# A change to a kernel

A Trainium2 kernel in Tile. Each change is traced through the code before it is run; then its result is given, and at the end why.

## The inputs

From the reference program:

~~~python
D_MODEL = 1024
BATCH = 1
SEQ = 512
DEPTH = 1
D_RNN = 512
RNN_BLOCKS = 8
RNN_BLOCK_DIM = D_RNN // RNN_BLOCKS
CONV_WIDTH = 4
LRU_C = 8.0
N_HEADS = 8
N_KV = 2
HPG = N_HEADS // N_KV
HEAD_DIM = 64
D_ATTN = N_HEADS * HEAD_DIM
D_MIX = D_RNN + D_ATTN
KV_W = N_KV * HEAD_DIM
CMP_LEN = 32
CMP_STRIDE = 16
CMP_HIDDEN = 256
SLC_BLK = 64
SLC_TOPN = 16
WIN = 512
WIN_Q_BLK = 128
SLC_Q_BLK = 64
FORCE_SCORE = 1.0e4
ROPE_THETA = 500000.0
ROPE_DIM = HEAD_DIM // 4
D_FF = -(-8 * D_MODEL // (3 * 256)) * 256
EPS = 1e-6
IN_SIZES = (D_RNN, D_RNN, D_ATTN, KV_W, KV_W, KV_W, KV_W, KV_W, KV_W, 3 * N_HEADS)
D_IN = sum(IN_SIZES)
SPLIT_POINTS = tuple(int(v) for v in np.cumsum(IN_SIZES)[:-1])
kernel_name = "hymba_rglru_nsa_hybrid"
~~~

The reference program's inputs, by name, type and shape:

~~~text
x: float32 [1, 512, 1024]
positions: int32 [1, 512]
attn_norm_w: float32 [1, 1024]
w_in: float32 [1, 1024, 2328]
conv_w: float32 [1, 4, 512]
conv_b: float32 [1, 512]
gate_a_w: float32 [1, 8, 64, 64]
gate_a_b: float32 [1, 512]
gate_x_w: float32 [1, 8, 64, 64]
gate_x_b: float32 [1, 512]
lru_lambda: float32 [1, 512]
q_norm_w: float32 [1, 64]
k_norm_w: float32 [1, 64]
cmp_pos: float32 [1, 32, 64]
cmp_k_w1: float32 [1, 2048, 256]
cmp_k_w2: float32 [1, 256, 64]
cmp_v_w1: float32 [1, 2048, 256]
cmp_v_w2: float32 [1, 256, 64]
rnn_out_norm_w: float32 [1, 512]
attn_out_norm_w: float32 [1, 512]
w_out: float32 [1, 1024, 1024]
ffn_norm_w: float32 [1, 1024]
w_gate: float32 [1, 1024, 2816]
w_up: float32 [1, 1024, 2816]
w_down: float32 [1, 2816, 1024]
~~~

## The kernel

This version passes the check below. Parts that the changes do not touch are left out, as marked.

~~~python
import math
from contextlib import ExitStack
import numpy as np
import concourse.bass as bass
import concourse.tile as tile
from concourse import mybir
from concourse._compat import with_exitstack
from concourse.masks import make_identity
F32 = mybir.dt.float32
F32R = mybir.dt.float32r
BF16 = mybir.dt.bfloat16
I32 = mybir.dt.int32
# ... lines 13 to 15 left out
PSUM = bass.MemoryType.PSUM
P = 128
T = 512
D = 1024
DF = 2816
NT = T // P
KC = D // P
HD = 64
NCMP = 31
CST = 16
CLEN = 32
HID = 256
EPS = 1e-6
NEG = -1.0e30
INV_FREQ = [float(v) for v in np.power(np.float64(500000.0), -np.arange(8) * 2.0 / 16.0).astype(np.float32)]
GELU_C0 = math.sqrt(2.0 / math.pi)
GELU_C1 = GELU_C0 * 0.044715
TWO_PI = 2.0 * math.pi
R_ANW, R_CW, R_CB, R_GA, R_GX, R_LAM, R_RW, R_AW, R_POS = 0, 8, 24, 28, 32, 36, 40, 44, 48
N_ROWS = 64
def _split(v, bits):
    m, e = math.frexp(v)
    return math.ldexp(round(m * (1 << bits)), e - bits)
@with_exitstack
def hybrid_layer(ctx, tc, x, pos, pack, w_in, gate_a, gate_x, qnw, knw, ck1, ck2, cv1, cv2, w_out, fnw, w_gate, w_up, w_down, out):
    nc = tc.nc
    V, S, G, PE = nc.vector, nc.scalar, nc.gpsimd, nc.tensor
# ... lines 43 to 63 stand in the diff
        mm(o, l[0], r[0], start, False)
        mm(o, l[0], r[1], False, False)
        mm(o, l[1], r[0], False, stop)
    def tp(o, i, n=P):
        PE.transpose(o, i, ident[:n, :n])
    def lo_of(o, full, hi):
        V.tensor_tensor(out=o, in0=full, in1=f(hi), op=ALU.subtract)
    def weights(src, a, b):
        raw = wst.tile([P, 1024], F32, tag="raw", bufs=3, name=nm("raw"))
        rv = raw[:, : a * b].rearrange("p (a b) -> p a b", a=a)
        if isinstance(src, list):
            for i, sv in enumerate(src):
                nc.sync.dma_start(out=rv[i * 64 : (i + 1) * 64], in_=sv)
        else:
            nc.sync.dma_start(out=rv, in_=src)
        hi = wst.tile([P, 1024], F32R, tag="whi", name=nm("whi"))
        lo = wst.tile([P, 1024], F32R, tag="wlo", name=nm("wlo"))
        S.copy(hi[:, : a * b], raw[:, : a * b])
        lo_of(lo[:, : a * b], raw[:, : a * b], hi[:, : a * b])
        return [tuple(t[:, : a * b].rearrange("p (a b) -> p a b", a=a)[:, i] for t in (hi, lo)) for i in range(a)]
# ... lines 84 to 91 stand in the diff
    V.tensor_copy(ident_b, ident)
    ones = cst.tile([P, P], F32, name="ones")
    V.memset(ones, 1.0)
    nhalf = cst.tile([P, 16], F32, name="nhalf")
    V.memset(nhalf, -0.5)
    mask_d = cst.tile([P, P], BF16, name="mask_d")
    G.memset(mask_d, 0.0)
    G.affine_select(out=mask_d, in_=mask_d, pattern=[[-1, P]], compare_op=ALU.is_ge, fill=NEG, base=0, channel_multiplier=1)
# ... lines 100 to 106 stand in the diff
    def col(r):
        return par[:, r : r + 1]
    def rsqrt(dst, src, n, w):
        ms = small([P, 16], "ms")[: src.shape[0], :w]
        V.tensor_scalar(ms, src, 1.0 / n, EPS, ALU.mult, ALU.add)
        G.tensor_tensor(out=dst, in0=ms, in1=nhalf[: src.shape[0], :w], op=ALU.pow)
    hTh = per.tile([P, KC, T], F32R, tag="hTh", name="hTh")
# ... lines 114 to 160 stand in the diff
    sb = cst.tile([P, 4], F32, name="sp_b")
    sc_ = cst.tile([P, 4], F32, name="sp_c")
    sd = cst.tile([P, 4], F32, name="sp_d")
    V.tensor_scalar(sb, lam, -1.0, None, ALU.mult)
    V.tensor_tensor(out=sa, in0=lam, in1=sb, op=ALU.max)
    S.activation(sa, sa, AF.Tanh, scale=1.0 / 32.0)
    V.tensor_scalar(sc_, sa, 1.0, None, ALU.add)
    V.reciprocal(sc_, sc_)
    V.tensor_scalar(sa, sa, -1.0, 1.0, ALU.mult, ALU.add)
    V.tensor_tensor(out=sa, in0=sa, in1=sc_, op=ALU.mult)
    for _ in range(4):
        V.tensor_tensor(out=sa, in0=sa, in1=sa, op=ALU.mult)
    V.tensor_scalar(sc_, sa, 2.0, None, ALU.add)
    V.reciprocal(sc_, sc_)
    V.tensor_tensor(out=sa, in0=sa, in1=sc_, op=ALU.mult)
    V.tensor_tensor(out=sc_, in0=sa, in1=sa, op=ALU.mult)
    V.tensor_scalar(sd, sc_, 1.0 / 17.0, 1.0 / 15.0, ALU.mult, ALU.add)
    for j in (13, 11, 9, 7, 5, 3, 1):
        V.tensor_tensor(out=sd, in0=sd, in1=sc_, op=ALU.mult)
        V.tensor_scalar(sd, sd, 1.0 / j, None, ALU.add)
    V.tensor_tensor(out=sd, in0=sd, in1=sa, op=ALU.mult)
    V.tensor_scalar(sb, sb, 0.0, None, ALU.max)
    V.scalar_tensor_tensor(out=sb, in0=sd, scalar=2.0, in1=sb, op0=ALU.mult, op1=ALU.add)
    V.tensor_scalar(sp2, sb, 2.0, None, ALU.mult)
    sp2n = cst.tile([P, 4], F32, name="sp2n")
    V.tensor_scalar(sp2n, sb, -4.0, None, ALU.mult)
    hb = cst.tile([P, 8], F32, name="hb")
    V.tensor_scalar(hb, par[:, R_GA : R_GA + 8], 0.5, None, ALU.mult)
    rwn = cst.tile([P, 4], F32, name="rwn")
    V.tensor_scalar(rwn, par[:, R_RW : R_RW + 4], -0.5, None, ALU.mult)
    gwr = wst.tile([P, 8, P], F32, tag="raw", bufs=3, name="gwr")
    G.memset(gwr, 0.0)
    for j, gsrc in enumerate((gate_a, gate_x)):
# ... lines 194 to 209 stand in the diff
            s = 3 - k
            V.scalar_tensor_tensor(out=c[:, s:], in0=xr[:, : T - s], scalar=col(R_CW + 4 * k + m), in1=c[:, s:], op0=ALU.mult, op1=ALU.add)
        h, l = b2("xch", F32R), b2("xcl", F32R)
# ... lines 213 to 313 stand in the diff
    nc.gpsimd.dma_start(out=kw, in_=knw.to_broadcast([P, HD]))
    V.tensor_scalar(qw, qw, 0.125, None, ALU.mult)
    def normrope(raw, wv, t0, nt, rows=P):
        nh = raw.shape[1]
        sq = b2("sq")[:rows, : nh * HD].rearrange("p (h d) -> p h d", d=HD)
        G.tensor_tensor(out=sq, in0=raw, in1=raw, op=ALU.mult)
        ss = small([P, 8], "ssh")[:rows, :nh]
        V.tensor_reduce(out=ss, in_=sq, axis=AX.X, op=ALU.add)
        rs = small([P, 8], "rsh")[:rows, :nh]
        rsqrt(rs, ss, HD, nh)
        V.tensor_tensor(out=raw, in0=raw, in1=rs.unsqueeze(2).to_broadcast([rows, nh, HD]), op=ALU.mult)
        G.tensor_tensor(out=raw, in0=raw, in1=wv[:rows].unsqueeze(1).to_broadcast([rows, nh, HD]), op=ALU.mult)
        hh = nh // nt
        xa = small([P, 8, 16], "rpa", bufs=2)[:rows, :nh]
        xb = small([P, 8, 16], "rpb", bufs=2)[:rows, :nh]
        for t in range(nt):
            r = raw[:, t * hh : (t + 1) * hh]
            ct = cos16[:rows, t0 + t].rearrange("p a b -> p (a b)").unsqueeze(1).to_broadcast([rows, hh, 16])
            st = [sin16[:rows, t0 + t, j].unsqueeze(1).to_broadcast([rows, hh, 8]) for j in range(2)]
            a_, b_ = xa[:, t * hh : (t + 1) * hh], xb[:, t * hh : (t + 1) * hh]
            V.tensor_tensor(out=a_, in0=r[:, :, 0:16], in1=ct, op=ALU.mult)
# ... lines 335 to 342 stand in the diff
                k = 2 * kk + a
                for t in range(NT):
                    mm3(acc[t][:, :n], hT(k, t * P, (t + 1) * P), ws[a], k == 0, k == KC - 1)
        return acc
    def dup(ap, nh):
        return ap.unsqueeze(2).to_broadcast([ap.shape[0], nh, 2, HD])
    def split_v(src, rt, t, br):
# ... lines 350 to 369 stand in the diff
        g = g2[t][:, 0:256].rearrange("p (j h d) -> p j h d", j=2, d=HD)
        S.activation(kraw[t // 2][:, t % 2, 2:4], g[:, 0], AF.Copy, scale=rt)
        split_v(g[:, 1], rt, t, 1)
        gt = cst.tile([P, 2, 4, 3], F32, name=f"gates{t}")
        rh = small([P, 1], "rh")
        V.tensor_scalar(rh, rt, 0.5, None, ALU.mult)
        gtf = gt.rearrange("p a b c -> p (a b c)")
# ... lines 377 to 411 stand in the diff
            G.memset(kt[:, 504:544], 0.0)
            S.copy(kt[0:64, 0:512], pt[0:64, :])
            S.copy(kt[64:128, 0:511], pt[64:128, 1:512])
            kts.append(kt)
# ... lines 416 to 441 stand in the diff
    for j in range(2):
# ... lines 443 to 449 stand in the diff
            a = b2("a").rearrange("p (l g c) -> p l g c", l=8, g=2)
            for g in range(2):
                src = cmp_in[j][g][:, 16 * u : 16 * u + 512].rearrange("p (c l s) -> p l s c", l=8, s=2) if False else None
                kt = cmp_in[j][g]
                src = kt[:, 16 * u * 0 : 512 + 0].rearrange("p (c l s) -> p l s c", c=CLEN, s=2)[:, :, 0, :] if u == 0 else \
                    kt[:, 16:528].rearrange("p (c l s) -> p l s c", c=CLEN, s=2)[:, :, 0, :]
                V.tensor_tensor(out=a[:, :, g], in0=src, in1=posT[:, 8 * u : 8 * u + 8].unsqueeze(2).to_broadcast([P, 8, CLEN]), op=ALU.add)
# ... lines 457 to 459 left out
        for kk in range(4):
            ws = weights(w1[kk * 512 : (kk + 1) * 512].rearrange("(a p) n -> p a n", p=P), 4, HID)
            for i in range(4):
                l = 4 * kk + i
                u, o = divmod(l, 8)
                st = (ah[u][:, o * 64 : (o + 1) * 64], al[u][:, o * 64 : (o + 1) * 64])
                mm3(ph[:64, :HID], st, ws[i], l == 0, l == 15)
        hz = b2("hz")[:64, :HID]
        hu = b2("hu")[:64, :HID]
        S.copy(hz, ph[:64, :HID])
        G.tensor_tensor(out=hu, in0=hz, in1=hz, op=ALU.mult)
        G.tensor_scalar(hu, hu, GELU_C1, GELU_C0, ALU.mult, ALU.add)
# ... lines 472 to 483 stand in the diff
            kr = small([64, 1, HD], "kr", bufs=1)
            S.copy(kr.rearrange("p a b -> p (a b)"), po[:64, :HD])
            normrope(kr, kw, 4, 1, rows=64)
            kd2 = small([64, 2, 2, HD], "kd2", F32R, bufs=1)
# ... lines 488 to 494 stand in the diff
        else:
            for g in range(2):
                rows = slice(g * CLEN, (g + 1) * CLEN)
# ... lines 498 to 524 stand in the diff
            for g in range(2):
                q = qT[i][g][:, h * P : (h + 1) * P]
                mm(scv[:, h, g], q, kcT[:, 0, g], False, False)
                mm(scv[:, h, g], q, kcT[:, 1, g], False, h == 3 and g == 1)
        sc8 = pc[:, :256].rearrange("p (a c) -> p a c", c=CLEN)
        mx = small([P, 8], "mx")
        V.tensor_reduce(out=mx, in_=sc8, axis=AX.X, op=ALU.max)
        V.tensor_scalar(mx, mx, -1.0e20, None, ALU.max)
        pcs = b2("pcs")[:, :256].rearrange("p (a c) -> p a c", c=CLEN)
        V.tensor_tensor(out=pcs, in0=sc8, in1=mx.unsqueeze(2).to_broadcast([P, 8, CLEN]), op=ALU.subtract)
        S.activation(pcs, pcs, AF.Exp)
        sm = small([P, 8], "sm")
        V.tensor_reduce(out=sm, in_=pcs, axis=AX.X, op=ALU.add)
        V.tensor_scalar(sm, sm, 1.0e-30, None, ALU.max)
        V.reciprocal(sm, sm)
# ... lines 540 to 546 stand in the diff
        S.copy(pch, pt[:64])
# ... lines 548 to 554 stand in the diff
                nmx = small([P, 4], "nmx")
# ... lines 556 to 562 stand in the diff
                        q = qT[i][g][:, h * P : (h + 1) * P]
                        mm(sv[:, hj], q, kh[:, :n], True, False)
                        mm(sv[:, hj], q, kl[:, :n], False, False)
                        mm(sv[:, hj, i * P : nk], ident_b, mask_d, False, True)
                    hs = slice(hb_ * per_bank, (hb_ + 1) * per_bank)
# ... lines 568 to 574 stand in the diff
                V.tensor_scalar(cf, rsum, 1.0e-30, None, ALU.max)
                V.reciprocal(cf, cf)
                V.tensor_tensor(out=cf, in0=cf, in1=gt[:, g, :, 1 + br], op=ALU.mult)
# ... lines 578 to 587 stand in the diff
                    mm3(po, vv, (ph_, pl_), False, br == 1 and j == i)
# ... lines 589 to 610 stand in the diff
            S.activation(xn[hf], x_sb[:, i, hf * 512 : (hf + 1) * 512], AF.Square, accum_out=ss2[:, hf : hf + 1])
        s1 = small([P, 1], "s1")
        V.tensor_tensor(out=s1, in0=ss2[:, 0:1], in1=ss2[:, 1:2], op=ALU.add)
        r2 = small([P, 1], "r2")
# ... lines 615 to 621 stand in the diff
            dh = h2h[:, 4 * hf : 4 * hf + 4, i * P : (i + 1) * P]
# ... lines 623 to 642 stand in the diff
                        l = tuple(w[:, mi * P : (mi + 1) * P] for w in wgt[j][k])
                        mm3(pp[:, :nn], l, (h2h[:, k, a0:a1], h2l[:, k, a0:a1]), k == 0, k == KC - 1)
                h, l = tiles[mi]
                tt = cst.tile([P, 544], F32, tag="misc", name=nm("ft"), bufs=3)[:, :nn]
                S.activation(tt, pg[:, :nn], AF.Tanh, scale=0.5)
                V.scalar_tensor_tensor(out=tt, in0=tt, scalar=1.0, in1=pg[:, :nn], op0=ALU.add, op1=ALU.mult)
                V.scalar_tensor_tensor(out=tt, in0=tt, scalar=0.5, in1=pu[:, :nn], op0=ALU.mult, op1=ALU.mult)
                S.copy(h[:, a0:a1], tt)
                lo_of(l[:, a0:a1], tt, h[:, a0:a1])
# ... lines 652 to 658 stand in the diff
        for kk in range(NK // 2):
            ws = weights(w_down[kk * 256 : (kk + 1) * 256, hf * 512 : (hf + 1) * 512].rearrange("(a p) n -> p a n", p=P), 2, 512)
            for a in range(2):
                k = 2 * kk + a
                if k < NK - TAIL:
                    for t in range(NT):
                        step(k, t, ws[a])
                else:
                    wl[k] = ws[a]
        for t in range(NT):
            for k in range(NK - TAIL, NK):
                step(k, t, wl[k])
            xs = x_sb[:, t, hf * 512 : (hf + 1) * 512]
            V.tensor_tensor(out=xs, in0=accs[t], in1=xs, op=ALU.add)
            nc.sync.dma_start(out=out[t * P : (t + 1) * P, hf * 512 : (hf + 1) * 512], in_=xs)
def kernel(**inputs):
# ... lines 675 to 682 left out
    ins = {
# ... lines 684 to 691 left out
    for name, v in ins.items():
        v = np.ascontiguousarray(v)
        arrays[f"in_{name}_dram"] = v
        args.append(nc.dram_tensor(f"in_{name}_dram", v.shape, mybir.dt.from_np(v.dtype), kind="ExternalInput").ap())
# ... lines 696 to 700 left out
~~~

## The check

Each version is built for the chip and then run in the instruction-level simulator with its race detector on. The run must end, and the outputs must be finite and agree with the reference within bounds. A version can fail by a data race, a semaphore race, a deadlock, NaN or inf, wrong values, a read of memory that it has not written, or a refusal by the build. The simulator fills memory that was never written with NaN and refuses most reads of bytes that still belong to an earlier tile. Tile gives a tile its slot at its first write; tiles of one tag take their slots in the order in which the code first writes them, while other ready work may be reordered; a deadlock over slots is found when the kernel is built. The race detector takes semaphore waits and drains, with what follows from them, as order. Queue order serves between TensorE's matmuls and transposes, except in the row-tile case below; on another engine it does not order a compute instruction's write after an earlier compute instruction's read, whatever the distance. It also counts as data races, when nothing orders them, two engines on one PSUM bank and 32-partition quadrant, reads included; two matmuls from different row tiles of one tiling mode into one bank and quadrant; and two Pool instructions in which different Q7 cores both read or both write the same 16 partitions, the cores being counted from each operand's start partition. A wait on an engine's compute instruction covers its earlier compute instructions. Most reads of SBUF or PSUM bytes last written under another tensor's name are refused, padding included.

## Change 1, to the kernel above

~~~diff
--- before.py
+++ after.py
@@ -43,21 +43,26 @@
     cst = ctx.enter_context(tc.tile_pool(name="cst", bufs=1))
     per = ctx.enter_context(tc.tile_pool(name="per", bufs=1))
     wst = ctx.enter_context(tc.tile_pool(name="wst", bufs=4))
-    big = ctx.enter_context(tc.tile_pool(name="big", bufs=44))
+    big = ctx.enter_context(tc.tile_pool(name="big", bufs=1))
     sml = ctx.enter_context(tc.tile_pool(name="sml", bufs=4))
-    psp = ctx.enter_context(tc.tile_pool(name="psp", bufs=8, space=PSUM))
+    psp = ctx.enter_context(tc.tile_pool(name="psp", bufs=2, space=PSUM))
     cnt = [0]
     def nm(s):
         cnt[0] += 1
         return f"{s}_{cnt[0]}"
-    def bank(s="ps"):
-        return psp.tile([P, 512], F32, tag="ps", name=nm(s))
-    def b2(s, dt=F32):
-        return big.tile([P, 512], dt, tag="big", name=nm(s))
+    SLOTS = {"pers": 22, "yr": 8, "tmp": 14}
+    def bank(s, tag):
+        return psp.tile([P, 512], F32, tag=tag, name=nm(s))
+    def b2(s, dt=F32, tag="tmp"):
+        return big.tile([P, 512], dt, tag=tag, name=nm(s), bufs=SLOTS[tag])
     def small(shape, s, dt=F32, bufs=None):
         return sml.tile(shape, dt, tag=s, name=nm(s), **({} if bufs is None else {"bufs": bufs}))
     def f(ap):
         return ap.bitcast(F32)
+    def after(ins, *prev):
+        for p in prev:
+            tc.add_manual_dep(ins.ins, p.ins.name, mybir.DependencyInfo(mybir.DependencyClass.NoSync, mybir.DependencyReason.DATA), reason="order")
+        return ins
     def mm(o, l, r, start, stop):
         PE.matmul(o, lhsT=l, rhs=r, start=start, stop=stop)
     def mm3(o, l, r, start, stop):
@@ -84,8 +89,12 @@
     x_sb = per.tile([P, NT, D], F32, name="x_sb")
     pk = cst.tile([P, 544], F32, tag="misc", name="pk", bufs=3)[:N_ROWS, :P]
     nc.scalar.dma_start(out=pk, in_=pack)
-    for t in range(NT):
-        (nc.sync if t % 2 == 0 else nc.scalar).dma_start(out=x_sb[:, t], in_=x[t * P : (t + 1) * P])
+    pi = cst.tile([8, P], I32, name="pi")
+    G.memset(pi, 0)
+    def load_x(t):
+        nc.sync.dma_start(out=x_sb[:, t], in_=x[t * P : (t + 1) * P])
+    load_x(0)
+    load_x(1)
     ident = cst.tile([P, P], F32, name="ident")
     make_identity(nc, ident)
     ident_b = cst.tile([P, P], BF16, name="ident_b")
@@ -100,7 +109,7 @@
     mask_x = cst.tile([P, 8, 56], BF16, name="mask_x")
     G.memset(mask_x, 0.0)
     G.affine_select(out=mask_x, in_=mask_x, pattern=[[0, 8], [-CST, 56]], compare_op=ALU.is_ge, fill=NEG, base=24 * CST - (CLEN - 1), channel_multiplier=1)
-    ptp = bank("ptp")
+    ptp = bank("ptp", "t")
     tp(ptp[:, :N_ROWS], pk, N_ROWS)
     par = cst.tile([P, N_ROWS], F32, name="par")
     V.tensor_copy(par, ptp[:, :N_ROWS])
@@ -114,47 +123,98 @@
     hTl = per.tile([P, KC, T], F32R, tag="hTl", name="hTl")
     ssx = cst.tile([P, NT], F32, name="ssx")
     rstd = cst.tile([P, NT], F32, name="rstd")
-    for t in range(NT):
-        for u in range(2):
-            pt = bank("xT")
-            for c in range(4):
-                tp(pt[:, c * P : (c + 1) * P], x_sb[:, t, (4 * u + c) * P : (4 * u + c + 1) * P])
-            for c in range(4):
-                k = 4 * u + c
-                S.activation(hTh[:, k, t * P : (t + 1) * P], pt[:, c * P : (c + 1) * P], AF.Copy, scale=col(R_ANW + k))
-                V.scalar_tensor_tensor(
-                    out=hTl[:, k, t * P : (t + 1) * P], in0=pt[:, c * P : (c + 1) * P], scalar=col(R_ANW + k),
-                    in1=f(hTh[:, k, t * P : (t + 1) * P]), op0=ALU.mult, op1=ALU.subtract)
-    for t in range(NT):
-        jk = b2("jk")
-        jk2 = b2("jk")
-        ss2 = small([P, 2], "ss2")
-        S.activation(jk, x_sb[:, t, :512], AF.Square, accum_out=ss2[:, 0:1])
-        S.activation(jk2, x_sb[:, t, 512:], AF.Square, accum_out=ss2[:, 1:2])
-        V.tensor_tensor(out=ssx[:, t : t + 1], in0=ss2[:, 0:1], in1=ss2[:, 1:2], op=ALU.add)
-    rsqrt(rstd, ssx, D, NT)
+    def x_half(hf):
+        for k in range(0, KC, 2):
+            pt = bank("xT", "st"[(k // 2) % 2])
+            for c in range(2):
+                for t in range(2):
+                    tp(pt[:, (2 * c + t) * P : (2 * c + t + 1) * P], x_sb[:, 2 * hf + t, (k + c) * P : (k + c + 1) * P])
+            for c in range(2):
+                src = pt[:, c * 256 : (c + 1) * 256]
+                hi = hTh[:, k + c, hf * 256 : (hf + 1) * 256]
+                S.activation(hi, src, AF.Copy, scale=col(R_ANW + k + c))
+                V.scalar_tensor_tensor(out=hTl[:, k + c, hf * 256 : (hf + 1) * 256], in0=src, scalar=col(R_ANW + k + c), in1=f(hi), op0=ALU.mult, op1=ALU.subtract)
+    def x_stats():
+        for t in range(NT):
+            jk = b2("jk")
+            jk2 = b2("jk")
+            ss2 = small([P, 2], "ss2")
+            S.activation(jk, x_sb[:, t, :512], AF.Square, accum_out=ss2[:, 0:1])
+            S.activation(jk2, x_sb[:, t, 512:], AF.Square, accum_out=ss2[:, 1:2])
+            V.tensor_tensor(out=ssx[:, t : t + 1], in0=ss2[:, 0:1], in1=ss2[:, 1:2], op=ALU.add)
+        rsqrt(rstd, ssx, D, NT)
     hT = lambda k, lo_, hi_: (hTh[:, k, lo_:hi_], hTl[:, k, lo_:hi_])
-    def proj_cm(c0):
-        acc = [bank("pcm") for _ in range(4)]
-        for kk in range(4):
-            ws = weights(w_in[kk * 256 : (kk + 1) * 256, c0 : c0 + 512].rearrange("(a p) n -> p a n", p=P), 2, 512)
+    def w_in_piece(kk, c0, n):
+        return weights(w_in[kk * 256 : (kk + 1) * 256, c0 : c0 + n].rearrange("(a p) n -> p a n", p=P), 2, n)
+    def proj_cm(c0, tags):
+        acc = [bank("pcm", tags[i]) for i in range(4)]
+        def step(w, k, a0, a1):
+            for m in range(4):
+                l = tuple(p[:, m * P : (m + 1) * P] for p in w)
+                mm3(acc[m][:, a0:a1], l, hT(k, a0, a1), k == 0 and a0 == 0, k == KC - 1)
+        if c0 == 0:
+            x_half(0)
+            ws = w_in_piece(0, c0, 512) + w_in_piece(1, c0, 512)
+            load_x(2)
+            load_x(3)
+            for k in range(4):
+                step(ws[k], k, 0, 256)
+            x_half(1)
+            for k in range(4):
+                step(ws[k], k, 256, 512)
+        for kk in range(2 if c0 == 0 else 0, 4):
+            ws = w_in_piece(kk, c0, 512)
             for a in range(2):
-                k = 2 * kk + a
-                for m in range(4):
-                    l = tuple(w[:, m * P : (m + 1) * P] for w in ws[a])
-                    mm3(acc[m], l, hT(k, 0, T), k == 0, k == KC - 1)
+                step(ws[a], 2 * kk + a, 0, T)
         return acc
     rbc = cst.tile([P, 544], F32, tag="misc", name="rbc", bufs=3)[:, :T]
-    xr_ps = proj_cm(0)
+    xr_ps = proj_cm(0, "aabb")
+    x_stats()
     dgs = []
     for t in range(NT):
         dg = small([P, P], "dg", bufs=2)
         V.tensor_scalar(dg, ident, rstd[:, t : t + 1], None, ALU.mult)
         dgs.append(dg)
-    prb = bank("prb")
+    prb = bank("prb", "s")
     for t in range(NT):
         mm(prb[:, t * P : (t + 1) * P], ones, dgs[t], True, True)
     S.copy(rbc, prb)
+    nc.gpsimd.dma_start(out=pi[0:4, :], in_=pos.rearrange("(t p) -> t p", p=P))
+    cpv = pos.rearrange("(c s) -> s c", s=CST)[CST - 1 : CST, 1:]
+    for g in range(2):
+        nc.gpsimd.dma_start(out=pi[4:5, g * CLEN : g * CLEN + NCMP], in_=cpv)
+    pf = cst.tile([P, 544], F32, tag="misc", name="pf", bufs=3)[:8, :P]
+    V.tensor_copy(pf, pi)
+    ppf = bank("ppf", "t")
+    tp(ppf[:, :8], pf, 8)
+    posf = cst.tile([P, 8], F32, name="posf")
+    V.tensor_copy(posf, ppf[:, :8])
+    ifr = cst.tile([P, 8], F32, name="ifr")
+    for i, v in enumerate(INV_FREQ):
+        V.memset(ifr[:, i : i + 1], v)
+    ang = cst.tile([P, 5, 8], F32, name="ang")
+    V.tensor_tensor(out=ang, in0=posf[:, 0:5].unsqueeze(2).to_broadcast([P, 5, 8]), in1=ifr.unsqueeze(1).to_broadcast([P, 5, 8]), op=ALU.mult)
+    c1 = _split(TWO_PI, 8)
+    c2 = _split(TWO_PI - c1, 11)
+    c3 = float(np.float32(TWO_PI - c1 - c2))
+    MAGIC = 12582912.0
+    cos16 = cst.tile([P, 5, 2, 8], F32, name="cos16")
+    sin16 = cst.tile([P, 5, 2, 8], F32, name="sin16")
+    for quarter, dst in ((0.25, cos16), (0.0, sin16)):
+        kq = small([P, 5, 8], "kq")
+        rd = small([P, 5, 8], "rd")
+        V.tensor_scalar(kq, ang, 1.0 / TWO_PI, quarter, ALU.mult, ALU.add)
+        V.tensor_scalar(kq, kq, MAGIC, None, ALU.add)
+        V.tensor_scalar(kq, kq, MAGIC, None, ALU.subtract)
+        V.scalar_tensor_tensor(out=rd, in0=kq, scalar=-c1, in1=ang, op0=ALU.mult, op1=ALU.add)
+        V.scalar_tensor_tensor(out=rd, in0=kq, scalar=-c2, in1=rd, op0=ALU.mult, op1=ALU.add)
+        V.scalar_tensor_tensor(out=rd, in0=kq, scalar=-c3, in1=rd, op0=ALU.mult, op1=ALU.add)
+        if quarter:
+            V.tensor_scalar(rd, rd, math.pi / 2, None, ALU.add)
+        V.tensor_scalar(rd, rd, 3.1415925, -3.1415925, ALU.min, ALU.max)
+        S.activation(dst[:, :, 0, :], rd, AF.Sin)
+    V.tensor_copy(cos16[:, :, 1, :], cos16[:, :, 0, :])
+    V.tensor_scalar(sin16[:, :, 1, :], sin16[:, :, 0, :], -1.0, None, ALU.mult)
     sp2 = cst.tile([P, 4], F32, name="sp2")
     lam = par[:, R_LAM : R_LAM + 4]
     sa = cst.tile([P, 4], F32, name="sp_a")
@@ -194,16 +254,21 @@
         gv = gsrc.rearrange("(m o) d e -> o d m e", o=2)
         for o in range(2):
             nc.gpsimd.dma_start(out=gwr[o * 64 : (o + 1) * 64, 4 * j : 4 * j + 4, o * 64 : (o + 1) * 64], in_=gv[o])
-    gwh = [b2("gwh", F32R) for _ in range(2)]
-    gwl = [b2("gwl", F32R) for _ in range(2)]
+    gwh = [b2("gwh", F32R, tag="pers") for _ in range(2)]
+    gwl = [b2("gwl", F32R, tag="pers") for _ in range(2)]
     for j in range(2):
         src = gwr[:, 4 * j : 4 * j + 4].rearrange("p a b -> p (a b)")
         S.copy(gwh[j], src)
         lo_of(gwl[j], src, gwh[j])
+    xrs = []
+    for m in range(4):
+        xr = b2("xr", tag="pers")
+        V.tensor_tensor(out=xr, in0=xr_ps[m], in1=rbc, op=ALU.mult)
+        xrs.append(xr)
+    gr_ps = proj_cm(512, "sstt")
     xc, xch, xcl = [], [], []
     for m in range(4):
-        xr = b2("xr")
-        V.tensor_tensor(out=xr, in0=xr_ps[m], in1=rbc, op=ALU.mult)
+        xr = xrs[m]
         c = b2("xc")
         V.tensor_scalar(c, xr, col(R_CW + 12 + m), col(R_CB + m), ALU.mult, ALU.add)
         for k in (2, 1, 0):
@@ -213,101 +278,63 @@
         S.copy(h, c)
         lo_of(l, c, h)
         xc.append(c), xch.append(h), xcl.append(l)
-    gr_ps = proj_cm(512)
-    ge = []
     zs = []
     for m in range(4):
-        z = b2("z")
+        z = b2("z", tag="pers")
         V.tensor_tensor(out=z, in0=gr_ps[m], in1=rbc, op=ALU.mult)
         zs.append(z)
-    vs_, bxs = [], []
+    tgs = []
     for m in range(4):
         tg = []
         for j in range(2):
-            pg = bank("pg")
+            pg = bank("pg", "st"[j])
             mm3(pg, (gwh[j][:, m * P : (m + 1) * P], gwl[j][:, m * P : (m + 1) * P]), (xch[m], xcl[m]), True, True)
-            tt = b2("tg")
+            tt = b2("tg", tag="yr")
             S.activation(tt, pg, AF.Tanh, bias=hb[:, 4 * j + m : 4 * j + m + 1], scale=0.5)
             tg.append(tt)
-        ta, ti = tg
-        v = b2("v")
-        S.activation(v, ta, AF.Tanh, bias=sp2[:, m : m + 1], scale=sp2[:, m : m + 1])
-        e = ta
-        S.activation(e, ta, AF.Exp, bias=sp2n[:, m : m + 1], scale=sp2n[:, m : m + 1])
-        V.scalar_tensor_tensor(out=ti, in0=ti, scalar=1.0, in1=xc[m], op0=ALU.add, op1=ALU.mult)
-        V.tensor_scalar(e, e, 0.5, 0.5, ALU.mult, ALU.add)
-        u = b2("u")
-        V.scalar_tensor_tensor(out=u, in0=v, scalar=1.0, in1=e, op0=ALU.add, op1=ALU.mult)
-        V.scalar_tensor_tensor(out=u, in0=u, scalar=2.0, in1=e, op0=ALU.subtract, op1=ALU.mult)
-        a = e
-        V.scalar_tensor_tensor(out=a, in0=v, scalar=1.0, in1=u, op0=ALU.subtract, op1=ALU.mult)
-        G.tensor_tensor(out=ti, in0=ti, in1=u, op=ALU.mult)
-        vs_.append(v), bxs.append((a, ti))
-        z = zs[m]
-        z2 = b2("z2")
-        G.tensor_tensor(out=z2, in0=z, in1=z, op=ALU.mult)
-        G.tensor_scalar(z2, z2, GELU_C1, GELU_C0, ALU.mult, ALU.add)
-        G.tensor_tensor(out=z2, in0=z2, in1=z, op=ALU.mult)
-        S.activation(z2, z2, AF.Tanh)
-        V.scalar_tensor_tensor(out=z, in0=z2, scalar=1.0, in1=z, op0=ALU.add, op1=ALU.mult)
-        ge.append(z)
-    for m in range(4):
-        S.activation(vs_[m], vs_[m], AF.Sqrt)
-    yrh, yrl = [], []
-    prs = bank("prs")
-    for m in range(4):
-        a, bx = bxs[m]
-        G.tensor_tensor(out=bx, in0=bx, in1=vs_[m], op=ALU.mult)
-        V.tensor_tensor_scan(out=bx, data0=a, data1=bx, initial=0.0, op0=ALU.mult, op1=ALU.add)
-        y = ge[m]
-        V.tensor_tensor(out=y, in0=y, in1=bx, op=ALU.mult)
-        G.tensor_tensor(out=a, in0=y, in1=y, op=ALU.mult)
-        h, l = b2("yrh", F32R), b2("yrl", F32R)
-        S.activation(h, y, AF.Copy, scale=rwn[:, m : m + 1])
-        V.scalar_tensor_tensor(out=l, in0=y, scalar=rwn[:, m : m + 1], in1=f(h), op0=ALU.mult, op1=ALU.subtract)
-        yrh.append(h), yrl.append(l)
-        for t in range(NT):
-            mm(prs[:, t : t + 1], a[:, t * P : (t + 1) * P], ones[:, 0:1], m == 0 and t == 0, m == 3 and t == 3)
+        tgs.append(tg)
+    def recurrence():
+        vs_, bxs, ge, tanhs = [], [], [], []
+        for m in range(4):
+            ta, ti = tgs[m]
+            v = b2("v", tag="pers")
+            S.activation(v, ta, AF.Tanh, bias=sp2[:, m : m + 1], scale=sp2[:, m : m + 1])
+            e = b2("e")
+            S.activation(e, ta, AF.Exp, bias=sp2n[:, m : m + 1], scale=sp2n[:, m : m + 1])
+            bx = b2("bx")
+            V.scalar_tensor_tensor(out=bx, in0=ti, scalar=1.0, in1=xc[m], op0=ALU.add, op1=ALU.mult)
+            V.tensor_scalar(e, e, 0.5, 0.5, ALU.mult, ALU.add)
+            u = b2("u")
+            V.scalar_tensor_tensor(out=u, in0=v, scalar=1.0, in1=e, op0=ALU.add, op1=ALU.mult)
+            V.scalar_tensor_tensor(out=u, in0=u, scalar=2.0, in1=e, op0=ALU.subtract, op1=ALU.mult)
+            V.scalar_tensor_tensor(out=e, in0=v, scalar=1.0, in1=u, op0=ALU.subtract, op1=ALU.mult)
+            G.tensor_tensor(out=bx, in0=bx, in1=u, op=ALU.mult)
+            vs_.append(v), bxs.append((e, bx))
+        for m in range(4):
+            z = zs[m]
+            z2 = b2("z2")
+            G.tensor_tensor(out=z2, in0=z, in1=z, op=ALU.mult)
+            G.tensor_scalar(z2, z2, GELU_C1, GELU_C0, ALU.mult, ALU.add)
+            G.tensor_tensor(out=z2, in0=z2, in1=z, op=ALU.mult)
+            tanhs.append(S.activation(z2, z2, AF.Tanh))
+            V.scalar_tensor_tensor(out=z, in0=z2, scalar=1.0, in1=z, op0=ALU.add, op1=ALU.mult)
+            ge.append(z)
+        for m in range(4):
+            after(S.activation(vs_[m], vs_[m], AF.Sqrt), *tanhs)
+        for m in range(4):
+            a, bx = bxs[m]
+            G.tensor_tensor(out=bx, in0=bx, in1=vs_[m], op=ALU.mult)
+            V.tensor_tensor_scan(out=bx, data0=a, data1=bx, initial=0.0, op0=ALU.mult, op1=ALU.add)
+            y = ge[m]
+            V.tensor_tensor(out=y, in0=y, in1=bx, op=ALU.mult)
+            G.tensor_tensor(out=a, in0=y, in1=y, op=ALU.mult)
+            h, l = b2("yrh", F32R, tag="yr"), b2("yrl", F32R, tag="yr")
+            S.activation(h, y, AF.Copy, scale=rwn[:, m : m + 1])
+            V.scalar_tensor_tensor(out=l, in0=y, scalar=rwn[:, m : m + 1], in1=f(h), op0=ALU.mult, op1=ALU.subtract)
+            yrh.append(h), yrl.append(l)
+            ysq.append(a)
+    yrh, yrl, ysq = [], [], []
     rsr = cst.tile([P, NT], F32, name="rsr")
-    rsqrt(rsr, prs[:, :NT], 4.0 * 512, NT)
-    pi = cst.tile([P, 544], I32, tag="misc", name="pi", bufs=3)[:8, :P]
-    G.memset(pi, 0)
-    nc.gpsimd.dma_start(out=pi[0:4, :], in_=pos.rearrange("(t p) -> t p", p=P))
-    cpv = pos.rearrange("(c s) -> s c", s=CST)[CST - 1 : CST, 1:]
-    for g in range(2):
-        nc.gpsimd.dma_start(out=pi[4:5, g * CLEN : g * CLEN + NCMP], in_=cpv)
-    pf = cst.tile([P, 544], F32, tag="misc", name="pf", bufs=3)[:8, :P]
-    V.tensor_copy(pf, pi)
-    ppf = bank("ppf")
-    tp(ppf[:, :8], pf, 8)
-    posf = cst.tile([P, 8], F32, name="posf")
-    V.tensor_copy(posf, ppf[:, :8])
-    ifr = cst.tile([P, 8], F32, name="ifr")
-    for i, v in enumerate(INV_FREQ):
-        V.memset(ifr[:, i : i + 1], v)
-    ang = cst.tile([P, 5, 8], F32, name="ang")
-    V.tensor_tensor(out=ang, in0=posf[:, 0:5].unsqueeze(2).to_broadcast([P, 5, 8]), in1=ifr.unsqueeze(1).to_broadcast([P, 5, 8]), op=ALU.mult)
-    c1 = _split(TWO_PI, 8)
-    c2 = _split(TWO_PI - c1, 11)
-    c3 = float(np.float32(TWO_PI - c1 - c2))
-    MAGIC = 12582912.0
-    cos16 = cst.tile([P, 5, 2, 8], F32, name="cos16")
-    sin16 = cst.tile([P, 5, 2, 8], F32, name="sin16")
-    for quarter, dst in ((0.25, cos16), (0.0, sin16)):
-        kq = small([P, 5, 8], "kq")
-        rd = small([P, 5, 8], "rd")
-        V.tensor_scalar(kq, ang, 1.0 / TWO_PI, quarter, ALU.mult, ALU.add)
-        V.tensor_scalar(kq, kq, MAGIC, None, ALU.add)
-        V.tensor_scalar(kq, kq, MAGIC, None, ALU.subtract)
-        V.scalar_tensor_tensor(out=rd, in0=kq, scalar=-c1, in1=ang, op0=ALU.mult, op1=ALU.add)
-        V.scalar_tensor_tensor(out=rd, in0=kq, scalar=-c2, in1=rd, op0=ALU.mult, op1=ALU.add)
-        V.scalar_tensor_tensor(out=rd, in0=kq, scalar=-c3, in1=rd, op0=ALU.mult, op1=ALU.add)
-        if quarter:
-            V.tensor_scalar(rd, rd, math.pi / 2, None, ALU.add)
-        V.tensor_scalar(rd, rd, 3.1415925, -3.1415925, ALU.min, ALU.max)
-        S.activation(dst[:, :, 0, :], rd, AF.Sin)
-    V.tensor_copy(cos16[:, :, 1, :], cos16[:, :, 0, :])
-    V.tensor_scalar(sin16[:, :, 1, :], sin16[:, :, 0, :], -1.0, None, ALU.mult)
     qw = cst.tile([P, HD], F32, name="qw")
     kw = cst.tile([P, HD], F32, name="kw")
     nc.gpsimd.dma_start(out=qw, in_=qnw.to_broadcast([P, HD]))
@@ -335,8 +362,8 @@
             V.tensor_tensor(out=b_[:, :, 8:16], in0=r[:, :, 0:8], in1=st[0], op=ALU.mult)
             V.tensor_tensor(out=b_[:, :, 0:8], in0=r[:, :, 8:16], in1=st[1], op=ALU.mult)
         V.tensor_tensor(out=raw[:, :, 0:16], in0=xa, in1=xb, op=ALU.add)
-    def proj_tm(c0, n):
-        acc = [bank("ptm") for _ in range(NT)]
+    def proj_tm(c0, n, tags):
+        acc = [bank("ptm", tags[t]) for t in range(NT)]
         for kk in range(4):
             ws = weights(w_in[kk * 256 : (kk + 1) * 256, c0 : c0 + n].rearrange("(a p) n -> p a n", p=P), 2, n)
             for a in range(2):
@@ -350,20 +377,27 @@
         h, l = vh[t // 2][:, t % 2, br], vl[t // 2][:, t % 2, br]
         S.activation(h, src, AF.Copy, scale=rt)
         V.scalar_tensor_tensor(out=l, in0=src, scalar=rt, in1=f(h), op0=ALU.mult, op1=ALU.subtract)
-    g1 = proj_tm(1536, 512)
-    kraw = [b2("kraw").rearrange("p (t h d) -> p t h d", t=2, d=HD) for _ in range(2)]
-    vh = [b2("vh", F32R).rearrange("p (t b g d) -> p t b g d", t=2, b=2, d=HD) for _ in range(2)]
-    vl = [b2("vl", F32R).rearrange("p (t b g d) -> p t b g d", t=2, b=2, d=HD) for _ in range(2)]
+    g1 = proj_tm(1536, 512, "aabb")
+    kraw = [b2("kraw", tag="pers").rearrange("p (t h d) -> p t h d", t=2, d=HD) for _ in range(2)]
+    vh = [b2("vh", F32R, tag="pers").rearrange("p (t b g d) -> p t b g d", t=2, b=2, d=HD) for _ in range(2)]
+    vl = [b2("vl", F32R, tag="pers").rearrange("p (t b g d) -> p t b g d", t=2, b=2, d=HD) for _ in range(2)]
     cvd = []
     for t in range(NT):
         rt = rstd[:, t : t + 1]
         g = g1[t].rearrange("p (j h d) -> p j h d", j=4, d=HD)
-        kcd = b2("kcd").rearrange("p (j a d) -> p j a d", j=4, d=HD)
+        kcd = b2("kcd", tag="pers").rearrange("p (j a d) -> p j a d", j=4, d=HD)
         S.activation(kcd, dup(g1[t][:, 0:256].rearrange("p (j d) -> p j d", d=HD), 4), AF.Copy, scale=rt)
         cvd.append(kcd)
         S.activation(kraw[t // 2][:, t % 2, 0:2], g[:, 2], AF.Copy, scale=rt)
         split_v(g[:, 3], rt, t, 0)
-    g2 = proj_tm(2048, 280)
+    recurrence()
+    q_ps = proj_tm(1024, 512, "sstt")
+    qraw = []
+    for t in range(NT):
+        rq = b2("qraw")
+        S.activation(rq, q_ps[t], AF.Copy, scale=rstd[:, t : t + 1])
+        qraw.append(rq)
+    g2 = proj_tm(2048, 280, "aabb")
     gates = []
     for t in range(NT):
         rt = rstd[:, t : t + 1]
@@ -377,35 +411,12 @@
         S.activation(gtf, g2[t][:, 256:280], AF.Tanh, scale=rh)
         V.tensor_scalar(gtf, gtf, 0.5, 0.5, ALU.mult, ALU.add)
         gates.append(gt)
-    kd = []
-    for u in range(2):
-        r = kraw[u].rearrange("p t h d -> p (t h) d")
-        normrope(r, kw, 2 * u, 2)
-        for t in range(2):
-            h, l = b2("kdh", F32R), b2("kdl", F32R)
-            hv = h.rearrange("p (h a d) -> p h a d", h=4, d=HD)
-            lv = l.rearrange("p (h a d) -> p h a d", h=4, d=HD)
-            src = dup(r[:, 4 * t : 4 * t + 4], 4)
-            S.copy(hv, src)
-            V.tensor_tensor(out=lv, in0=src, in1=f(hv), op=ALU.subtract)
-            kd.append((h, l))
-    kT = []
-    for h in range(4):
-        pair = []
-        for j in range(2):
-            pt = bank("kTp")
-            for t in range(NT):
-                tp(pt[:, t * P : (t + 1) * P], f(kd[t][j][:, h * P : (h + 1) * P]))
-            kt = b2("kT", F32R)
-            S.copy(kt, pt)
-            pair.append(kt)
-        kT.append(pair)
     posT = par[:, R_POS : R_POS + 16]
     cmp_in = []
     for j in range(2):
         kts = []
         for g in range(2):
-            pt = bank("cT")
+            pt = bank("cT", "t")
             for t in range(NT):
                 tp(pt[:, t * P : (t + 1) * P], cvd[t][:, 2 * j + g].rearrange("p a d -> p (a d)"))
             kt = cst.tile([P, 544], F32, tag="misc", name=nm("cmpT"), bufs=3)
@@ -416,26 +427,6 @@
         cmp_in.append(kts)
         if j == 0:
             pass
-    q_ps = proj_tm(1024, 512)
-    qT = []
-    for t in range(NT):
-        rq = b2("qraw")
-        S.activation(rq, q_ps[t], AF.Copy, scale=rstd[:, t : t + 1])
-        r = rq.rearrange("p (h d) -> p h d", d=HD)
-        normrope(r, qw, t, 1)
-        pair = []
-        for g in range(2):
-            qd = b2("qd", F32R)
-            qv = qd.rearrange("p (h a d) -> p h a d", h=4, d=HD)
-            S.copy(qv[:, :, 0], r[:, 4 * g : 4 * g + 4])
-            V.tensor_tensor(out=qv[:, :, 1], in0=r[:, 4 * g : 4 * g + 4], in1=f(qv[:, :, 0]), op=ALU.subtract)
-            pt = bank("qTp")
-            for h in range(4):
-                tp(pt[:, h * P : (h + 1) * P], f(qd[:, h * P : (h + 1) * P]))
-            qt = b2("qT", F32R)
-            S.copy(qt, pt)
-            pair.append(qt)
-        qT.append(pair)
     kcT = cst.tile([P, 2, 2, CLEN], F32R, name="kcT")
     vz = cst.tile([64, 2, 2, HD], F32R, name="vz")
     G.memset(f(vz), 0.0)
@@ -443,7 +434,7 @@
         w1, w2 = ((ck1, ck2), (cv1, cv2))[j]
         w2s = cst.tile([P, 2, HD], F32, tag="w2s", name=nm("w2s"), bufs=2)
         nc.gpsimd.dma_start(out=w2s, in_=w2.rearrange("(a p) n -> p a n", p=P))
-        ph = bank("ph")
+        ph = bank("ph", "s")
         ah = [b2("ah", F32R) for _ in range(2)]
         al = [b2("al", F32R) for _ in range(2)]
         for u in range(2):
@@ -472,12 +463,12 @@
         G.tensor_tensor(out=hu, in0=hu, in1=hz, op=ALU.mult)
         S.activation(hu, hu, AF.Tanh)
         V.scalar_tensor_tensor(out=hz, in0=hu, scalar=1.0, in1=hz, op0=ALU.add, op1=ALU.mult)
-        pt = bank("hTp")
+        pt = bank("hTp", "t")
         for a in range(2):
             tp(pt[:, a * 64 : (a + 1) * 64], hz[:, a * P : (a + 1) * P], 64)
         hTt = small([P, 2, 64], "hTt", bufs=2)
         S.activation(hTt.rearrange("p a b -> p (a b)"), pt[:, :128], AF.Copy, scale=0.5)
-        po = bank("cmo")
+        po = bank("cmo", "s")
         for a in range(2):
             mm(po[:64, :HD], hTt[:, a], w2s[:, a], a == 0, a == 1)
         if j == 0:
@@ -488,7 +479,7 @@
             src = kr.to_broadcast([64, 2, HD])
             S.copy(kd2[:, 0], src)
             V.tensor_tensor(out=kd2[:, 1], in0=src, in1=f(kd2[:, 0]), op=ALU.subtract)
-            pk2 = bank("kcTp")
+            pk2 = bank("kcTp", "t")
             for a in range(2):
                 tp(pk2[:, a * 64 : (a + 1) * 64], f(kd2[:, a].rearrange("p a d -> p (a d)")), 64)
             S.copy(kcT.rearrange("p a g c -> p (a g c)"), pk2[:, :128])
@@ -498,27 +489,65 @@
                 src = po[rows, :HD]
                 S.copy(vz[rows, 0, g], src)
                 V.tensor_tensor(out=vz[rows, 1, g], in0=src, in1=f(vz[rows, 0, g]), op=ALU.subtract)
-    for hf in range(2):
-        ws = []
-        for c in range(2):
-            ws += weights(w_out[c * 256 : (c + 1) * 256, hf * 512 : (hf + 1) * 512].rearrange("(a p) n -> p a n", p=P), 2, 512)
+    qT = []
+    for t in range(NT):
+        r = qraw[t].rearrange("p (h d) -> p h d", d=HD)
+        normrope(r, qw, t, 1)
+        pair = []
+        for g in range(2):
+            qd = b2("qd", F32R)
+            qv = qd.rearrange("p (h a d) -> p h a d", h=4, d=HD)
+            S.copy(qv[:, :, 0], r[:, 4 * g : 4 * g + 4])
+            V.tensor_tensor(out=qv[:, :, 1], in0=r[:, 4 * g : 4 * g + 4], in1=f(qv[:, :, 0]), op=ALU.subtract)
+            pt = bank("qTp", "t")
+            for h in range(4):
+                tp(pt[:, h * P : (h + 1) * P], f(qd[:, h * P : (h + 1) * P]))
+            qt = b2("qT", F32R, tag="pers")
+            S.copy(qt, pt)
+            pair.append(qt)
+        qT.append(pair)
+    kd = []
+    for u in range(2):
+        r = kraw[u].rearrange("p t h d -> p (t h) d")
+        normrope(r, kw, 2 * u, 2)
+        for t in range(2):
+            h, l = b2("kdh", F32R, tag="pers"), b2("kdl", F32R, tag="pers")
+            hv = h.rearrange("p (h a d) -> p h a d", h=4, d=HD)
+            lv = l.rearrange("p (h a d) -> p h a d", h=4, d=HD)
+            src = dup(r[:, 4 * t : 4 * t + 4], 4)
+            S.copy(hv, src)
+            V.tensor_tensor(out=lv, in0=src, in1=f(hv), op=ALU.subtract)
+            kd.append((h, l))
+    kT = []
+    for h in range(4):
+        pair = []
+        for j in range(2):
+            pt = bank("kTp", "t")
+            for t in range(NT):
+                tp(pt[:, t * P : (t + 1) * P], f(kd[t][j][:, h * P : (h + 1) * P]))
+            kt = b2("kT", F32R, tag="pers")
+            S.copy(kt, pt)
+            pair.append(kt)
+        kT.append(pair)
+    prs = bank("prs", "b")
+    for m in range(4):
         for t in range(NT):
-            po = bank("por")
-            for m in range(4):
-                mm3(po, (yrh[m][:, t * P : (t + 1) * P], yrl[m][:, t * P : (t + 1) * P]), ws[m], m == 0, m == 3)
-            xs = x_sb[:, t, hf * 512 : (hf + 1) * 512]
-            V.scalar_tensor_tensor(out=xs, in0=po, scalar=rsr[:, t : t + 1], in1=xs, op0=ALU.mult, op1=ALU.add)
-    wo = [weights([w_out[512 + g * 256 + c * HD : 512 + g * 256 + (c + 1) * HD].unsqueeze(1) for g in range(2)], 1, D)[0] for c in range(4)]
+            mm(prs[:, t : t + 1], ysq[m][:, t * P : (t + 1) * P], ones[:, 0:1], m == 0 and t == 0, m == 3 and t == 3)
+    rsqrt(rsr, prs[:, :NT], 4.0 * 512, NT)
     fbc = cst.tile([P, D], F32, name="fbc")
     nc.gpsimd.dma_start(out=fbc, in_=fnw.to_broadcast([P, D]))
-    h2h = per.tile([P, KC, T], F32R, tag="hTh", name="h2h")
-    h2l = per.tile([P, KC, T], F32R, tag="hTl", name="h2l")
+    p_ar = per.tile([P, KC, T], F32, tag="hTh", name="p_ar")
+    t_ar = per.tile([P, KC, T], F32R, tag="hTl", name="t_ar")
+    turn = {"p": 0, "t": 0}
+    def arena(key):
+        turn[key] += 1
+        return (p_ar if key == "p" else t_ar)[:, turn[key] % KC]
     def attention(i):
         nk = (i + 1) * P
         n = max(256, nk)
         per_bank = 2 if n == 256 else 1
         gt = gates[i]
-        pc = bank("pc")
+        pc = bank("pc", "s")
         scv = pc[:, :256].rearrange("p (h g c) -> p h g c", h=4, g=2)
         mm(pc[:, :256].rearrange("p (a c) -> p a c", c=CLEN), ident_b, mask_x[:, :, 24 - 8 * i : 56 - 8 * i], True, False)
         for h in range(4):
@@ -540,7 +569,7 @@
         V.tensor_tensor(out=sm.rearrange("p (h g) -> p h g", g=2), in0=sm.rearrange("p (h g) -> p h g", g=2),
                         in1=gt[:, :, :, 0].rearrange("p g h -> p h g"), op=ALU.mult)
         G.tensor_tensor(out=pcs, in0=pcs, in1=sm.unsqueeze(2).to_broadcast([P, 8, CLEN]), op=ALU.mult)
-        pt = bank("pcT")
+        pt = bank("pcT", "t")
         for h in range(4):
             tp(pt[:64, h * P : (h + 1) * P], pcs[:, 2 * h : 2 * h + 2].rearrange("p a c -> p (a c)"))
         pch, pcl = b2("pch", F32R)[:64], b2("pcl", F32R)[:64]
@@ -548,7 +577,7 @@
         lo_of(pcl, pt[:64], pch)
         yT = b2("yT").rearrange("p (c q) -> p c q", q=P)
         for g in range(2):
-            po = bank("po")
+            po = bank("po", "a")
             mm3(po, tuple(vz[:, a].rearrange("p g d -> p (g d)") for a in range(2)), (pch, pcl), True, False)
             for br in range(2):
                 kh, kl = kT[2 * br + g]
@@ -556,7 +585,7 @@
                 rsum = small([P, 4], "rsum")
                 ps_ = []
                 for hb_ in range(4 // per_bank):
-                    sb_ = bank("s")
+                    sb_ = bank("s", "s")
                     sv = sb_[:, : n * per_bank].rearrange("p (h k) -> p h k", k=n)
                     for hj in range(per_bank):
                         h = hb_ * per_bank + hj
@@ -568,7 +597,7 @@
                     V.tensor_reduce(out=nmx[:, hs], in_=sv[:, :, :nk], axis=AX.X, op=ALU.max, negate=True)
                     for hj in range(per_bank):
                         h = hb_ * per_bank + hj
-                        p_ = b2("p")
+                        p_ = arena("p")
                         S.activation(p_[:, :nk], sv[:, hj, :nk], AF.Exp, bias=nmx[:, h : h + 1], accum_out=rsum[:, h : h + 1])
                         ps_.append(p_)
                 cf = small([P, 4], "cf")
@@ -578,10 +607,10 @@
                 for h in range(4):
                     G.tensor_scalar(ps_[h][:, :nk], ps_[h][:, :nk], cf[:, h : h + 1], 1.0, ALU.mult, ALU.mult)
                 for j in range(i + 1):
-                    pt = bank("pT")
+                    pt = bank("pT", "t")
                     for h in range(4):
                         tp(pt[:, h * P : (h + 1) * P], ps_[h][:, j * P : (j + 1) * P])
-                    ph_, pl_ = b2("pTh", F32R), b2("pTl", F32R)
+                    ph_, pl_ = arena("t"), arena("t")
                     S.copy(ph_, pt)
                     lo_of(pl_, pt, ph_)
                     vv = tuple(z[j // 2][:, j % 2, br].rearrange("p g d -> p (g d)") for z in (vh, vl))
@@ -589,22 +618,44 @@
             S.copy(yT[g * 64 : (g + 1) * 64], po[g * 64 : (g + 1) * 64].rearrange("p (c q) -> p c q", q=P))
         sq = b2("ysq").rearrange("p (c q) -> p c q", q=P)
         G.tensor_tensor(out=sq, in0=yT, in1=yT, op=ALU.mult)
-        pss = bank("pss")
+        pss = bank("pss", "t")
         for c in range(4):
             mm(pss[:, 0:1], sq[:, c], ones[:, 0:1], c == 0, c == 3)
         G.tensor_tensor(out=yT, in0=yT, in1=par[:, R_AW : R_AW + 4].unsqueeze(2).to_broadcast([P, 4, P]), op=ALU.mult)
-        yh, yl = b2("yh", F32R), b2("yl", F32R)
+        yh, yl = b2("yh", F32R, tag="pers"), b2("yl", F32R, tag="pers")
         yf = yT.rearrange("p c q -> p (c q)")
         S.copy(yh, yf)
         lo_of(yl, yf, yh)
         ra = small([P, 1], "ra")
         rsqrt(ra, pss[:, 0:1], 512, 1)
-        for hf in range(2):
-            pw = bank("pw")
+        return yh, yl, ra
+    ys = [attention(i) for i in range(NT)]
+    for hf in range(2):
+        ws = []
+        for c in range(2):
+            ws += weights(w_out[c * 256 : (c + 1) * 256, hf * 512 : (hf + 1) * 512].rearrange("(a p) n -> p a n", p=P), 2, 512)
+        for t in range(NT):
+            po = bank("por", "b")
+            for m in range(4):
+                mm3(po, (yrh[m][:, t * P : (t + 1) * P], yrl[m][:, t * P : (t + 1) * P]), ws[m], m == 0, m == 3)
+            xs = x_sb[:, t, hf * 512 : (hf + 1) * 512]
+            V.scalar_tensor_tensor(out=xs, in0=po, scalar=rsr[:, t : t + 1], in1=xs, op0=ALU.mult, op1=ALU.add)
+    wo = [[], []]
+    for hf in range(2):
+        for c in range(2):
+            src = [w_out[512 + g * 256 + 2 * c * HD : 512 + g * 256 + 2 * (c + 1) * HD, hf * 512 : (hf + 1) * 512].rearrange("(a p) n -> p a n", p=HD) for g in range(2)]
+            wo[hf] += weights(src, 2, 512)
+    h2h = per.tile([P, KC, T], F32R, tag="hTh", name="h2h")
+    h2l = per.tile([P, KC, T], F32R, tag="hTl", name="h2l")
+    for hf in range(2):
+        for i in range(NT):
+            yh, yl, ra = ys[i]
+            pw = bank("pw", "ab"[i % 2])
             for c in range(4):
-                mm3(pw, (yh[:, c * P : (c + 1) * P], yl[:, c * P : (c + 1) * P]), tuple(w[:, hf * 512 : (hf + 1) * 512] for w in wo[c]), c == 0, c == 3)
+                mm3(pw, (yh[:, c * P : (c + 1) * P], yl[:, c * P : (c + 1) * P]), wo[hf][c], c == 0, c == 3)
             xs = x_sb[:, i, hf * 512 : (hf + 1) * 512]
             V.scalar_tensor_tensor(out=xs, in0=pw, scalar=ra, in1=xs, op0=ALU.mult, op1=ALU.add)
+    def norm2(i):
         ss2 = small([P, 2], "ss2")
         xn = [b2("xn") for _ in range(2)]
         for hf in range(2):
@@ -615,7 +666,7 @@
         rsqrt(r2, s1, D, 1)
         for hf in range(2):
             V.scalar_tensor_tensor(out=xn[hf], in0=x_sb[:, i, hf * 512 : (hf + 1) * 512], scalar=r2, in1=fbc[:, hf * 512 : (hf + 1) * 512], op0=ALU.mult, op1=ALU.mult)
-            pt = bank("h2p")
+            pt = bank("h2p", "t")
             for c in range(4):
                 tp(pt[:, c * P : (c + 1) * P], xn[hf][:, c * P : (c + 1) * P])
             pv = pt.rearrange("p (c q) -> p c q", q=P)
@@ -623,20 +674,23 @@
             S.copy(dh, pv)
             V.tensor_tensor(out=h2l[:, 4 * hf : 4 * hf + 4, i * P : (i + 1) * P], in0=pv, in1=f(dh), op=ALU.subtract)
     for i in range(NT):
-        attention(i)
+        norm2(i)
     gh, gl = [], []
+    gtags = [t for t in ("yr", "tmp", "pers") for _ in range(SLOTS[t])]
+    def gtag():
+        return gtags.pop(0)
     SPLIT_TILES = 4
     for grp in range(DF // 256):
         wg = [weights(wsrc[kk * 512 : (kk + 1) * 512, grp * 256 : (grp + 1) * 256].rearrange("(a p) n -> p a n", p=P), 4, 256)
               for kk in range(2) for wsrc in (w_gate, w_up)]
         wgt = {0: wg[0] + wg[2], 1: wg[1] + wg[3]}
-        tiles = [(b2("gh", F32R), b2("gl", F32R)) for _ in range(2)]
+        tiles = [(b2("gh", F32R, tag=gtag()), b2("gl", F32R, tag=gtag())) for _ in range(2)]
         for h, l in tiles:
             gh.append(h), gl.append(l)
         pieces = [(0, 256), (256, 512)] if grp < SPLIT_TILES // 2 else [(0, 512)]
         for a0, a1 in pieces:
             for mi in range(2):
-                pg, pu = bank("fg"), bank("fu")
+                pg, pu = bank("fg", "s"), bank("fu", "t")
                 nn = a1 - a0
                 for j, pp in enumerate((pg, pu)):
                     for k in range(KC):
@@ -652,7 +706,7 @@
     NK = DF // P
     TAIL = 4
     for hf in range(2):
-        accs = [bank("fd") for _ in range(NT)]
+        accs = [bank("fd", ("aabb", "sstt")[hf][t]) for t in range(NT)]
         def step(k, t, w):
             mm3(accs[t], (gh[k][:, t * P : (t + 1) * P], gl[k][:, t * P : (t + 1) * P]), w, k == 0, k == NK - 1)
         wl = {}
~~~

### Trace

1. The diff, in order.
 - Pools: `big` goes from one tag with 44 slots to `SLOTS = {"pers": 22, "yr": 8, "tmp": 14}`. `psp` goes from 8 shared banks to tags s, t, a, b with 2 each. `after` adds a NoSync edge.
 - Loads: `pi` becomes its own [8,128] tile. x tiles load in pairs through `load_x`.
 - `x_half`, `x_stats` and `proj_cm` in column halves, on banks `aabb` or `sstt`.
 - The position and rope block moves up.
 - `gwh`, `gwl`, `xr`, `z` become `pers`, the gate outputs `yr`. `recurrence()` runs after g1, and `ysq` is kept.
 - `proj_tm` takes bank tags. `qraw` is drained early.
 - The `qT`, `kd`, `kT` blocks move after the compression block, all tagged `pers`.
 - Attention uses arenas over `hTh`/`hTl`; the w_out passes and norm2 come after attention.
 - FFN tiles take all 44 big slots; banks s/t, then `aabb`/`sstt`.

2. Totals. 22 + 8 + 14 = 44 slots of 2 KiB, equal to the old pool. PSUM: 4 tags x 2 = 8 banks, the whole of PSUM. `pi` adds 512 bytes per partition before padding, and the other sizes repeat. Growth is small; no space question arises.

3. Split accumulation in `proj_cm(0, "aabb")`. Could the second column half add onto stale data? `k == 0 and a0 == 0` sets start only for columns 0:256 at k=0. The Trainium skill's PSUM page says this clears the written bits of the whole 2 KiB bank on the quadrants written. The pass over 256:512 at k=0 therefore finds clear bits and overwrites; k=1..3 add; k=4..7 run over 0:512 and add. Closed by the zero region.

4. Half loads. `x_half(0)` reads x tiles 0 and 1 only, from `load_x(0)` and `load_x(1)`. `load_x(2)` and `load_x(3)` precede `x_half(1)`, and `x_stats()` follows the whole call. Each transposed tile goes to column (2c+t)*128, so each 256-wide slice is one k. All bytes are written before they are read.

5. Banks up to attention. `xr_ps` holds a,a,b,b. `ptp`, `xT`, `prb`, `ppf` use s and t. `xr_ps` is drained into the four `xr` tiles before `gr_ps` takes s,s,t,t; `z` drains that before `pg`. g1 takes the a and b banks, q_ps s and t, g2 a and b after g1's readers. Each tag turns over through readers already traced, needing at most 2 banks.

6. `yr` and `tmp`. The eight `tg` tiles fill `yr`; `recurrence()` reads all of them in its first loop, before `yrh`/`yrl` are written. In `tmp`, after recurrence, the four `ysq` tiles stay and `qraw` adds four, making 8. In compression `ah` and `al` add 4, making 12, and `a` makes 13; then `hz` and `hu` make 14 after `a` is released. The peak equals 14 and fits.

7. `pers`, first part. Writes in order: `gwh`, `gwl` 4, `xr` 4 (8), `z` 4 (12), then `kcd` 4, `kraw` 2, `vh` 2, `vl` 2 (22). `v` needs four more in `recurrence()`. Its slots come from `gwh`/`gwl`, whose last readers are the `pg` matmuls before g1, and from `xr`, last read by the convolution. No circle here.

8. `pers`, second part. At the moved blocks, `gwh`, `gwl`, `xr`, `z`, `v` and `kcd` all have their last reader behind them. Left are `kraw` 2, `vh` 2, `vl` 2 = 6. `qt = b2("qT", F32R, tag="pers")` runs 4 x 2 = 8 times: 14. `h, l = b2("kdh", F32R, tag="pers"), b2("kdl", F32R, tag="pers")` runs 2 x 2 times with two tiles each: 8 more, 22. The tag is exactly full while `kd` is written.

9. Can the eight `kT` tiles then get slots? After the second u, `kraw` has no reader left, so 2 slots free. `kt` for h=0, j=0 and j=1 take them: `vh`/`vl` 4 + `qT` 8 + `kd` 8 + `kT` 2 = 22. The third, h=1 j=0, needs another release.

10. Who could release one? `vh` and `vl` are read by `split_v`'s consumers in attention, in the P·V matmuls. `qT[i]` is read in attention, which also reads `kT[2 * br + g]`, all four pairs, so it lies behind the waiting tile. Only `kd` remains. Its reader is `tp(pt[:, t * P : (t + 1) * P], f(kd[t][j][:, h * P : (h + 1) * P]))`: for every h in 0..3, every t is read. Each of the four j=0 tiles is therefore needed until h=3, j=0, the seventh bank, and each j=1 tile until the eighth.

11. Can the transposes run ahead to h=3 without a `kT` slot? `pt = bank("kTp", "t")` has 2 banks. Banks 1 and 2 (h=0) are released by the copies into the two `kT` tiles that got slots. Banks 3 and 4 (h=1, j=0 and 1) can be filled. Bank 5 needs the release of bank 3, which is `S.copy(kt, pt)` into the third `kT`, which waits for a slot. Bank 7 is never reached, so no `kd` tile is released. The circle: third `kT` slot → `kd` release → seventh transpose group → fifth bank → copy into the third `kT`. Reordering of other ready work does not help: first writes of one tag keep code order, and with the third `kT` 4 + 8 + 8 + 3 = 23 exceeds 22.

12. Could `kd` be released earlier by a separate lifetime per 128-column block? A slot belongs to the whole [P, 512] tile and is released after all its accessors, so no.

13. Remaining places, briefly. In attention `yh`/`yl` need 2 `pers` slots per i, and `qT[i]` frees 2, so 20 + 2 = 22 would have held. `wo` keeps four `whi`/`wlo` pairs against bufs=4, the earlier w_out pieces being consumed. The arena rotates through 8 slices of tiles that Tile tracks for dependencies. `SLOTS` sums to 44 = 11 groups x 4 FFN tiles.

14. Weighing. Split accumulation, banks and the other tags close. The `pers` shortage at the third `kT` tile follows from counts alone on every schedule and appears when the slots are assigned at build. The forecast is a deadlock over slots.

Verdict before the run: it deadlocks (chance of passing: 4 in 100).

### Result

The version deadlocked.

~~~text
DeadlockException: Deadlock detected!
Tile kTp_342_1781 (needed by I-1782, InstMatmult from kernel.py::73) is waiting for a slot of tag 't' of pool 'psp' (bufs=2); all of that tag's slots are held by kTp_338_1767, kTp_340_1774.
Tile kT_339_1772 (needed by I-1773, InstTensorCopy from kernel.py::529) is waiting for a slot of tag 'pers' of pool 'big' (bufs=22); all of that tag's slots are held by kT_335_1758, kT_337_1765, kdh_320_1718, kdh_322_1722, kdh_330_1745, kdh_332_1749, kdl_321_1719, kdl_323_1723, kdl_331_1746, kdl_333_1750, qT_274_1579, qT_277_1589, qT_286_1615, qT_289_1625, qT_298_1651, qT_301_1661, qT_310_1687, qT_313_1697, vh_123_857, vh_124_858, vl_125_859, vl_126_860.
Tile whi_625_3397 (needed by I-3399, InstTensorCopy from kernel.py::86) is waiting for a slot of tag 'whi' of pool 'wst' (bufs=4); all of that tag's slots are held by whi_573_3148, whi_576_3155, whi_579_3162, whi_582_3169.
Tile raw_633_3413 (needed by I-3414, InstDMACopy from kernel.py::83) is waiting for a slot of tag 'raw' of pool 'wst' (bufs=3); all of that tag's slots are held by raw_624_3395, raw_627_3401, raw_630_3407.
If the tiles on a line above must be live at the same time, raise bufs= for their tag or give some of them another tag.
  line 751, in kernel: with tile.TileContext(nc) as tc:
~~~

## Trying a fix

Steps 8 to 11 found this: `kT_339` waits for a `pers` slot while eight `kdh`/`kdl` tiles hold theirs, and the two `kTp` banks wait behind it. A repair must house the short-lived `kd` tiles elsewhere; `tmp` has room after `qT`.

~~~diff
--- before.py
+++ after.py
@@ -512,5 +512,5 @@
         normrope(r, kw, 2 * u, 2)
         for t in range(2):
-            h, l = b2("kdh", F32R, tag="pers"), b2("kdl", F32R, tag="pers")
+            h, l = b2("kdh", F32R), b2("kdl", F32R)
             hv = h.rearrange("p (h a d) -> p h a d", h=4, d=HD)
             lv = l.rearrange("p (h a d) -> p h a d", h=4, d=HD)
~~~

`pers` then needs at most `kraw` 2, `vh`/`vl` 4, `qT` 8 and `kT` 8, which is 22; in attention 20 plus `yh`/`yl` 2. In `tmp`, four `ysq` tiles, eight `kd` tiles and one `sq` make at most 13 of 14, `qraw` being read already. The `whi` and `raw` waits should clear once attention runs. A numerical or race fault that the deadlock hid remains possible, but none shows in the printed lines. Chance of passing: 88 in 100.

The patched version passed the check.

The run confirms the repair: the build ends, with no deadlock behind the `kT` block, and the outputs agree; the patched version was not run on a chip. The patch cures the fault, adds no manual dependency and keeps the change except for one line's tag. With `ysq` 4 and `kd` 8 live, `tmp` has two slots left. The words "must house" above are too strict: by the same count, with the `kd` and `kT` blocks placed before the `qT` block, `vh`/`vl` 4, `kd` 8 and `kT` 8 make 20 of 22. That order was not run. The printed code shows no other place to mend.

## Why change 1 failed

The rule is Tile's: a slot belongs to a tile until its last accessor, and tiles of one tag take slots in the order in which the code writes them. Before the change, one tag of 44 slots and eight shared banks protected these lines.

On a chip. The build stops while the instructions are being ordered, so no program exists and nothing reaches a chip.

The trace in hindsight. The forecast was right, and steps 8 to 11 decided it.

Step 5, headed "Banks up to attention", says "Each tag turns over through readers already traced". For the `kTp` banks of tag t, which also come before attention, this is false, as step 11 finds. Step 14 repeats it where it says that the banks close.

Step 6: "`hz` and `hu` make 14" counts `ah` and `al` still live. `S.copy(hz, ph[:64, :HD])` follows every matmul that reads them, so 4 + 4 + 2 = 10 are live there; the peak counted is 13.

Step 7: "Writes in order" lists `kcd` 4 first; the loop over `t` interleaves the first writes of `kcd` with those of `kraw`, `vh` and `vl`. Its total of 22 holds.

Step 8: "exactly full while `kd` is written" counts `kraw[0]` as live to the end. Its last readers are the copies of the first `u`, which come before the `kd` writes of the second, so 21 are live at the last `kd` write. The 20 that remain for the `kT` block are not affected.

The first result alone leaves the places after the `kT` block in step 13 unsettled; the patched version, which has the same code there, passed.

To carry over. When a change alters a tag's slots, the tiles that share it or the order of their first writes, count each tag's live tiles at every first write. Where the tag is full, check whether every tile that could release a slot has a reader that must come after the waiting one, also through the PSUM banks between them.
